# A change to a kernel

A Trainium2 kernel in raw Bass. Each change is traced through the code before it is run; then its result is given, and at the end why.

## The inputs

From the reference program:

~~~python
D_MODEL = 2048
BATCH = 1
SEQ = 256
DEPTH = 1
CHUNK = 64
HEAD_DIM = 64
A_Q_HEADS = D_MODEL // 2 // HEAD_DIM
A_KV_HEADS = A_Q_HEADS // 8
A_GROUP = A_Q_HEADS // A_KV_HEADS
A_WINDOW = 128
A_WINDOW_CHUNKS = A_WINDOW // CHUNK
B_HEADS = D_MODEL // 2 // HEAD_DIM
B_LEFT_CHUNKS = 8
B_REL_CLIP = 256
T5_BUCKETS = 32
T5_MAX_DIST = 128
D_FF = -(-8 * D_MODEL // (3 * 256)) * 256
A_QW = A_Q_HEADS * HEAD_DIM
A_KVW = A_KV_HEADS * HEAD_DIM
B_W = B_HEADS * HEAD_DIM
IN_COLS = A_QW + 2 * A_KVW + 3 * B_W + 2 * D_MODEL
EPS = 1e-6
NEG = -1e30
kernel_name = 'hybrid_swa_sink_chunk_relbias_block'
_drawn_inputs = setup_inputs
def setup_inputs(seed: int = 0) -> dict:
    key = jax.random.key(seed)
    ks = jax.random.split(key, 17)
    def nrm(k, shape, scale):
        return jax.random.normal(k, shape, jnp.float32) * scale
    return {
        'x': nrm(ks[0], (BATCH, SEQ, D_MODEL), 1.0),
        'norm_mix_g': 1.0 + nrm(ks[1], (DEPTH, D_MODEL), 0.02),
        'w_in': nrm(ks[2], (DEPTH, D_MODEL, IN_COLS), D_MODEL ** -0.5),
        'q_norm_a': 1.0 + nrm(ks[3], (DEPTH, HEAD_DIM), 0.02),
        'k_norm_a': 1.0 + nrm(ks[4], (DEPTH, HEAD_DIM), 0.02),
        'sink_a': nrm(ks[5], (DEPTH, A_Q_HEADS), 1.0),
        't5_bias': nrm(ks[6], (T5_BUCKETS, A_Q_HEADS), 0.3),
        'q_norm_b': 1.0 + nrm(ks[7], (DEPTH, HEAD_DIM), 0.02),
        'k_norm_b': 1.0 + nrm(ks[8], (DEPTH, HEAD_DIM), 0.02),
        'rel_bias_b': nrm(ks[9], (DEPTH, B_HEADS, 2 * B_REL_CLIP + 1), 0.3),
        'w_branch_a': nrm(ks[10], (DEPTH, A_QW, D_MODEL), A_QW ** -0.5),
        'w_branch_b': nrm(ks[11], (DEPTH, B_W, D_MODEL), B_W ** -0.5),
        'w_out': nrm(ks[12], (DEPTH, D_MODEL, D_MODEL), D_MODEL ** -0.5),
        'norm_ffn_g': 1.0 + nrm(ks[13], (DEPTH, D_MODEL), 0.02),
        'w_ffn_gate': nrm(ks[14], (DEPTH, D_MODEL, D_FF), D_MODEL ** -0.5),
        'w_ffn_up': nrm(ks[15], (DEPTH, D_MODEL, D_FF), D_MODEL ** -0.5),
        'w_ffn_down': nrm(ks[16], (DEPTH, D_FF, D_MODEL), D_FF ** -0.5),
    }
def setup_inputs(seed=0):
    import zlib
    import numpy as np
    out = dict(_drawn_inputs(seed))
    spreads = {}
    factors = {'norm_mix_g': 8.0,
     'q_norm_a': 8.0,
     'k_norm_a': 8.0,
     'sink_a': 8.0,
     'q_norm_b': 8.0,
     'k_norm_b': 8.0,
     'norm_ffn_g': 3.788}
    for name, (base, spread) in spreads.items():
        noise = np.random.default_rng([zlib.crc32(name.encode()), seed]).standard_normal(out[name].shape)
        drawn = base * np.exp(spread * noise) if base else spread * noise
        out[name] = __import__('jax').numpy.asarray(drawn.astype(out[name].dtype))
    for name, factor in factors.items():
        out[name] = (out[name] * factor).astype(out[name].dtype)
    return out
~~~

## The kernel

This version passes the check below. Parts that the changes do not touch are left out, as marked.

~~~python
from contextlib import ExitStack
import numpy as np
import concourse.bass as bass
from concourse import mybir
F32 = mybir.dt.float32
F32R = mybir.dt.float32r
ACT = mybir.ActivationFunctionType
ALU = mybir.AluOpType
AX = mybir.AxisListType
P = 128
COLS = 512
GROUP = COLS // P
HD = 64
PIECE_KT = 2
CHUNK_KT = 4
# ... lines 16 to 19 left out
UNIT_KT = 4
UNIT = UNIT_KT * COLS
# ... lines 22 to 29 left out
class Job:
    def __init__(self, kind, n, weight, row0, col0, cols, kts, lhs, kt0, pair):
# ... lines 32 to 34 left out
        self.weight, self.row0, self.col0, self.cols = weight, row0, col0, cols
        self.kts, self.pieces = kts, kts // PIECE_KT
        self.lhs, self.kt0 = lhs, kt0
# ... lines 38 to 44 left out
def stepped(a, b, i, deep=True):
    j = Job(a.kind, a.n + (b.n - a.n) * i, a.weight, a.row0, a.col0 + (b.col0 - a.col0) * i, a.cols, a.kts, a.lhs,
            a.kt0, a.pair)
# ... lines 48 to 52 left out
    if a.set is not None:
# ... lines 54 to 56 left out
        j.before = stepped(a.before, b.before, i, False)
    return j
def plan(d, qa, kva, qb):
# ... lines 60 to 63 left out
    def job(kind, n, weight, row0, col0, cols, kts, lhs, kt0, pair=None):
        if pair is None:
            pair = turn[0]
            turn[0] ^= 1
        jobs.append(Job(kind, n, weight, row0, col0, cols, kts, lhs, kt0, pair))
# ... lines 69 to 96 left out
        j.before = last_of.get(j.pair)
# ... lines 98 to 108 left out
class Unit:
    def __init__(self, panel, name, raw, kt0):
        self.panel, self.name, self.raw, self.kt0 = panel, name, raw, kt0
        self.index = self.hi = self.lo = 0
class Panel:
    def __init__(self, n, kind, col, kts, prev):
        self.n, self.kind, self.col, self.kts, self.prev = n, kind, col, kts, prev
        self.block = self.block_slot = self.row = self.down = 0
        self.unit, self.order = {}, []
        self.slot, self.landed = {}, {}
    def add_unit(self, name, raw, kt0):
        self.unit[name] = Unit(self, name, raw, kt0)
    def add_products(self):
# ... lines 122 to 124 left out
        rest = self.kts // UNIT_KT - 2
        for half in range(2):
            for i in range(rest):
                name = f"N{2 * half + i}"
                self.add_unit(name, name, (2 + i) * UNIT_KT)
# ... lines 130 to 140 left out
class Load:
    def __init__(self, panel, name, half, kt0):
        self.panel, self.name, self.half, self.kt0 = panel, name, half, kt0
# ... lines 144 to 147 left out
def plan_panels(kt, ff_cols, d_cols, first_index):
    last_out = Panel(-1, "out", d_cols - 1, kt, None)
    for i in range(kt // UNIT_KT):
        last_out.add_unit(f"O{i}", f"O{i}", i * UNIT_KT)
    panels = []
    def panel(kind, col, kts):
        panels.append(Panel(len(panels), kind, col, kts, panels[-1] if panels else None))
        panels[-1].add_products()
        return panels[-1]
# ... lines 157 to 167 left out
    for p in panels:
        short = p.kind == "down" and p.col == 0 and p.kts < kt
        for name in SHORT_ORDER if short else ORDER if p.n else FIRST_ORDER:
            owner = p.prev if name[-1] == "-" else last_out if name[0] == "O" else p
            if name[0:2] in owner.unit:
                p.order.append(owner.unit[name[0:2]])
        if p is panels[-1]:
            p.order += [p.unit[name] for name in ("N2", "N3") if name in p.unit]
        for u in p.order:
            u.index = index
            index += 1
    return last_out, panels
def plan_splits(units, first_out, pieces):
    hi = [first_out, pieces - 2, pieces, None]
    lo = [first_out, pieces - 2, pieces]
    for u in units:
        if u.panel.n == 1 and hi[-1] is None:
            hi[-1] = pieces
        u.hi = min((i for i in range(HI_SLOTS) if hi[i] is not None), key=lambda i: hi[i])
        u.lo = min(range(LO_SLOTS), key=lambda i: lo[i])
        u.hi_after, u.lo_after = hi[u.hi], lo[u.lo]
        hi[u.hi] = lo[u.lo] = u.index + 1
def plan_loads(units, first_free):
    loads, held, count = [], [None] * QUAD_SLOTS, [0] * QUAD_SLOTS
    needs = {"M1": ("11",), "M5": ("12",), "M6": ("22",), "M2": ("21",)}
    where = {"11": (0, 0), "12": (1, 0), "21": (0, UNIT_KT), "22": (1, UNIT_KT)}
    for u in units:
        for name in needs.get(u.name, (u.name,) if u.name[0] in "NO" else ()):
            half, kt0 = where.get(name) or (int(u.name[1]) // 2 if u.name[0] == "N" else 0, u.kt0)
            loads.append(Load(u.panel, name, half, kt0))
# ... lines 198 to 205 left out
    for load in loads:
        slot = min(range(QUAD_SLOTS), key=lambda i: first_free[i] if held[i] is None else last_use(held[i]))
        load.slot = slot
        if held[slot] is not None:
            load.freed = ("sum", held[slot].panel) if held[slot].name == "11" else ("lo", last_use(held[slot]))
        held[slot] = load
        count[slot] += 1
        load.panel.slot[load.name] = slot
        load.panel.landed[load.name] = 16 * count[slot]
    return loads
def build(nc, x, norm_mix_g, w_in, q_norm_a, k_norm_a, sink_a, t5_bias, q_norm_b, k_norm_b, rel_bias_b,
          w_branch_a, w_branch_b, w_out, norm_ffn_g, w_ffn_gate, w_ffn_up, w_ffn_down, onehot, out):
    _, S, D = x.shape
    T = S // P
    KT = D // P
    NB = D // COLS
# ... lines 222 to 224 left out
    KVH = KVA // HD
# ... lines 226 to 232 left out
    PIECES = jobs[-1].piece0 + jobs[-1].pieces
    last_out, panels = plan_panels(KT, w_ffn_gate.shape[2] // COLS, NB, PIECES)
    units = [u for panel in panels for u in panel.order]
    loads = plan_loads(units, [PIECES - 2 * RAW_SLOTS + 2 * slot + 2 for slot in range(RAW_SLOTS)] + [0, 1])
    SETS = 2 + max(j.set for j in jobs if j.set is not None)
# ... lines 238 to 242 left out
    with ExitStack() as ctx:
# ... lines 244 to 252 left out
        def sem(name):
            return ctx.enter_context(nc.semaphore(name))
# ... lines 255 to 301 left out
        part = at("part", [P, T, 2 * COLS], F32, o_gate)
# ... lines 303 to 336 left out
        bank = [ctx.enter_context(nc.psum_tensor(f"bank{i}", [P, COLS], F32)) for i in range(8)]
        S_BANK, T_BANK = 4, 6
# ... lines 339 to 342 left out
        piece_used = sem("piece_used")
# ... lines 344 to 368 left out
        xT_ready = sem("xT_ready")
        heads_ready = sem("heads_ready")
        q_ss_ready = sem("q_ss_ready")
        q_rs_ready = sem("q_rs_ready")
        heads_normed = sem("heads_normed")
        turned = sem("turned")
        qk_ready = sem("qk_ready")
        v_ready = sem("v_ready")
        scores_ready = sem("scores_ready")
        scores_read = sem("scores_read")
        top_ready = sem("top_ready")
        exp_ready = sem("exp_ready")
        prob_ready = sem("prob_ready")
        prob_turned = sem("prob_turned")
        probT_ready0 = sem("probT_ready0")
        probT_ready1 = sem("probT_ready1")
        o_summed = sem("o_summed")
        o_hi = sem("o_hi")
        o_ready = sem("o_ready")
        ga_ready = sem("ga_ready")
        ga_open = sem("ga_open")
        gb_open = sem("gb_open")
        branch_a_gated = sem("branch_a_gated")
        branch_b_gated = sem("branch_b_gated")
        merged = sem("merged")
        rows_hi = sem("rows_hi")
        mT_ready = sem("mT_ready")
        fT_ready = sem("fT_ready")
        quad_landed = [sem(f"quad_landed{i}") for i in range(QUAD_SLOTS)]
# ... lines 398 to 403 stand in the diff
        q_summed = sem("q_summed")
        m1_copied = sem("m1_copied")
        m5_copied = sem("m5_copied")
        c_seeded = sem("c_seeded")
        e_seeded = sem("e_seeded")
        x21_ready = sem("x21_ready")
        xs_summed = sem("xs_summed")
        xs_hi_ready = sem("xs_hi_ready")
        xs_ready = sem("xs_ready")
        f21_ready = sem("f21_ready")
        fs_summed = sem("fs_summed")
        fs_hi_ready = sem("fs_hi_ready")
        fs_ready = sem("fs_ready")
        h_stored = sem("h_stored")
        evacuated0 = sem("evacuated0")
        evacuated1 = sem("evacuated1")
        out_added0 = sem("out_added0")
        out_added1 = sem("out_added1")
        h_ready = sem("h_ready")
        gate_open = sem("gate_open")
        gate_ready = sem("gate_ready")
        hidden_ready = sem("hidden_ready")
        lhs = {"x": (xT_hi, xT_lo), "o": (oT_hi, oT_lo), "m": (mT_hi, mT_lo)}
        flhs = {"gu": (xT_hi, xT_lo, xs_hi, xs_lo), "down": (fT_hi, fT_lo, fs_hi, fs_lo)}
        def evacuated(j):
            return {"qk": lambda: (heads_ready, j.set + 1), "kv": lambda: (heads_ready, j.set + 1),
                    "v": lambda: (v_ready, j.n + 1), "ga": lambda: (ga_ready, j.n + 1),
                    "gb": lambda: (gb_open, T * (j.n + 1)), "ba": lambda: (branch_a_gated, T * (j.n + 1)),
                    "bb": lambda: (branch_b_gated, T * (j.n + 1)), "out": lambda: (h_ready, j.n + 1)}[j.kind]()
# ... lines 433 to 438 left out
        def columns(j):
            return bass.ds(j.n * COLS, COLS) if not isinstance(j.n, int) else slice(j.n * COLS, (j.n + 1) * COLS)
        def columns_of(n):
            return slice(n * COLS, (n + 1) * COLS)
        def downs_before(panel):
            return len([p for p in panels if p.kind == "down" and p.n < panel.n])
        def hidden_turned(panel):
            return T * panel.col - panel.block - (panel.block_slot > 0)
        def groups(n):
            return bass.ds(n * GROUP, GROUP) if not isinstance(n, int) else slice(n * GROUP, (n + 1) * GROUP)
        def tokens(t):
            return slice(t * P, (t + 1) * P)
# ... lines 451 to 467 left out
        def sums(panel, name):
            return {"P": 3 * panel.n + 1, "R": 3 * panel.n + 2, "Z": 3 * panel.n + 3}[name]
        def a_bank(panel):
            return bank[0]
        def b_bank(panel):
            return bank[1]
        def c_bank(panel):
            return bank[2 + 2 * ((panel.n + 1) % 2)]
        def e_bank(panel):
            return bank[3 + 2 * ((panel.n + 1) % 2)]
        block = ctx.enter_context(nc.Block())
        @block.sync
        def _(sp):
            x_view = x[0].rearrange("(t p) d -> p t d", p=P)
            out_view = out[0].rearrange("(t p) d -> p t d", p=P)
            def load_chunk(j, q):
                c = j.piece0 // 2 + q
                slot = c % RAW_SLOTS
                if c >= RAW_SLOTS:
                    sp.wait_ge(lo_ready, 2 * (c - RAW_SLOTS) + 2 + j.off)
                w = weights[j.weight]
                rows = slice(j.row0 + q * CHUNK_KT * P, j.row0 + (q + 1) * CHUNK_KT * P)
                src = w[0, rows, bass.ds(j.col0, j.cols)].rearrange("(k p) n -> p k n", p=P)
                dst = raw[:, slot, 0:CHUNK_KT * j.cols].rearrange("p (k n) -> p k n", n=j.cols)
                sp.dma_start(dst, src).then_inc(landed[slot], 16)
            def load_first(j, k):
                width = PIECE_KT * P
                cs = slice(k * width, (k + 1) * width)
                sp.dma_start(x_rows[:, :, cs], x_view[:, :, cs]).then_inc(x_landed[k], 16)
                src = weights[j.weight][0, cs, bass.ds(j.col0, j.cols)].rearrange("(k p) n -> p k n", p=P)
                dst = raw[:, k // 2, k % 2 * PIECE_KT * COLS:(k % 2 + 1) * PIECE_KT * COLS]
                sp.dma_start(dst.rearrange("p (k n) -> p k n", n=COLS), src).then_inc(first_landed[k], 16)
            def load_bias(i):
                b, n = i % 2, i // 2
                slot = i % BIAS_SLOTS
                if i >= BIAS_SLOTS:
                    sp.wait_ge(scores_read, i - BIAS_SLOTS + 1)
# ... lines 505 to 510 left out
                for p0, key0, keys in parts:
                    rows = bass.AP(src.tensor, src.offset + 2 * n * pitch + origin + p0 + key0,
                                   [[1, HP], [pitch, 2], [1, keys]])
                    sp.dma_start(bias[p0:p0 + HP, slot, :, key0:key0 + keys], rows).then_inc(bias_landed[slot], 16)
            def do_job(j):
                for q in range(j.pieces // 2):
                    if j.prev is None:
# ... lines 518 to 522 left out
                    if i >= 0 and i // 2 < NATT:
                        if i == 0:
                            sp.wait_ge(table_stored, 16)
                            sp.wait_ge(masks_ready, 1)
                        load_bias(i // 2)
                if j.kind == "bb" and j.first:
                    sp.wait_ge(o_ready, NATT)
                    sp.dma_start(h[:], x_view).then_inc(h_landed, 16)
            sp.dma_start(mix_rows[:], norm_mix_g[0].rearrange("(k p) -> k p", p=P)).then_inc(mix_landed, 16)
            run(sp, do_job)
            def load_quad(load):
                panel, name, slot, freed = load.panel, load.name, load.slot, load.freed
                if freed is None:
                    if slot < RAW_SLOTS:
                        sp.wait_ge(lo_ready, PIECES - 2 * RAW_SLOTS + 2 * slot + 2)
                    else:
                        sp.wait_ge(piece_used, FIRST_OUT)
                elif freed[0] == "sum":
                    sp.wait_ge(sum_ready, sums(freed[1], "Z"))
                else:
                    sp.wait_ge(lo_ready, freed[1] + 1)
                if panel.kind == "out":
                    w, row0, col0 = w_out, load.kt0 * P, panel.col * COLS
                elif panel.kind == "gu":
                    w, row0 = (w_ffn_gate, w_ffn_up)[load.half], load.kt0 * P
                    col0 = panel.col * COLS
                else:
                    w, row0 = w_ffn_down, (panel.row + load.kt0) * P
                    col0 = (2 * panel.col + load.half) * COLS
                src = w[0, row0:row0 + UNIT_KT * P, col0:col0 + COLS].rearrange("(k p) n -> p k n", p=P)
                sp.dma_start(quad[slot][:].rearrange("p (k n) -> p k n", n=COLS), src).then_inc(quad_landed[slot], 16)
            for load in loads:
                load_quad(load)
            last = panels[-1]
            cs = slice(2 * last.col * COLS, 2 * (last.col + 1) * COLS)
            last_gu = [panel for panel in panels if panel.kind == "gu"][-1]
            sp.wait_ge(piece_used, last_gu.index("M3", "M7") + 1)
            sp.wait_ge(out_added0, 16 * (last.down - last.col))
            sp.wait_ge(out_added1, 16 * (last.down - last.col))
# ... lines 562 to 573 stand in the diff
            def in_order(ins):
                steps[0] += 1
                ins.then_inc(pool_step, 1)
                pool.wait_ge(pool_step, steps[0])
            in_order(nc.gpsimd.memset(ident[:], 0.0))
            nc.gpsimd.affine_select(out=ident[:], in_=ident[:], compare_op=ALU.not_equal, fill=1.0, base=0,
                                    pattern=[[-1, P]], channel_multiplier=1).then_inc(ident_ready, 1)
            in_order(nc.gpsimd.memset(minus_half[:], -0.5))
            pool.dma_start(g_rows[0:KT, :], norm_ffn_g[0].rearrange("(k p) -> k p", p=P)).then_inc(g_landed, 16)
            for r, g in enumerate((q_norm_a, k_norm_a, q_norm_b, k_norm_b)):
                pool.dma_start(g_rows[KT + r:KT + r + 1, :],
                              bass.AP(g.tensor, g.offset, [[HD, 1], [0, 2], [1, HD]])).then_inc(g_landed, 16)
            pool.dma_start(sink[:], bass.AP(sink_a.tensor, sink_a.offset, [[0, P], [1, HA]])).then_inc(sink_landed, 16)
            pool.dma_start(t5[:], t5_bias).then_inc(t5_landed, 16)
            pool.dma_start(t5_hot[:], onehot).then_inc(t5_landed, 16)
            def rsqrt(dst, mean, sums, n, width, ready):
                in_order(nc.gpsimd.tensor_scalar(mean, sums, 1.0 / n, EPS, ALU.mult, ALU.add))
                nc.gpsimd.tensor_tensor(dst, mean, minus_half[:, 0:width], ALU.pow).then_inc(ready, 1)
            pool.wait_ge(x_ss_ready, T)
            rsqrt(x_rs[:], x_ms[:], x_ss[:], D, T, x_rs_ready)
            pool.wait_ge(table_copied, 1)
            pool.dma_start(table, table_sb[:]).then_inc(table_stored, 16)
            for j in (j for j in jobs if j.kind in ("qk", "kv")):
                width = T * (j.cols if j.kind == "qk" else KVA) // HD
                pool.wait_ge(q_ss_ready, j.set + 1)
                if j.set:
                    pool.wait_ge(heads_normed, j.set)
                rsqrt(q_rs[:, 0:width], q_ms[:, 0:width], q_ss[:, 0:width], HD, width, q_rs_ready)
            out_view = out[0].rearrange("(t p) d -> p t d", p=P)
            def store_h(n):
                cs = columns_of(n)
                pool.wait_ge(h_ready, n + 1)
                pool.dma_start(out_view[:, :, cs], h[:, :, cs]).then_inc(h_stored, 16)
            for n in range(NB - 1):
                store_h(n)
            def sum_q(panel):
                pool.wait_ge(quad_landed[panel.slot["22"]], panel.landed["22"])
                pool.wait_ge(sum_ready, sums(panel, "P"))
                pool.dma_start(quad[panel.slot["12"]][:], quad[panel.slot["22"]][:],
                               accum_op=ALU.add).then_inc(q_summed, 16)
            def add_out(panel, half):
                evacuated, added = ((evacuated0, out_added0), (evacuated1, out_added1))[half]
                cs = slice((2 * panel.col + half) * COLS, (2 * panel.col + half + 1) * COLS)
                pool.wait_ge(evacuated, T * (panel.down + 1))
                pool.dma_start(out_view[:, :, cs], evac[:], accum_op=ALU.add).then_inc(added, 16)
            for panel in panels:
# ... lines 620 to 625 left out
                if panel.prev is not None and panel.prev.kind == "down":
# ... lines 627 to 629 left out
        def _(act):
            A = nc.scalar.activation
            def split_hi(j, k):
                p = j.piece0 + k
                c = p // 2
                if j.prev is None:
# ... lines 636 to 640 left out
                w = PIECE_KT * j.cols
                A(w_hi[:, p % SPLIT_SLOTS, 0:w], raw[:, c % RAW_SLOTS, (p % 2) * w:(p % 2 + 1) * w],
                  ACT.Copy).then_inc(hi_ready, 1)
            def out_of_psum(j, dst, cols, func=ACT.Copy, scale=x_rs):
                for t in range(T):
                    ins = A(dst(t), bank[2 * j.pair + t][:, cols], func, scale=scale[:, t:t + 1])
# ... lines 647 to 658 left out
            def turned_to_hi(j, dst, at_group):
                act.wait_ge(turned, j.set + 1)
                for t in range(T):
                    A(dst[:, groups(at_group), tokens(t)], bank[T_BANK + t][:].rearrange("p (k s) -> p k s", k=GROUP),
                      ACT.Copy).then_inc(rows_hi, 1)
            def turned_to_heads(j):
# ... lines 665 to 667 left out
                for t in range(T):
                    if j.kind == "kv":
                        dst, kvs = kT_a[:, :, tokens(t)], KVH
                        scale = g_col[:, 2 * KT + 1:2 * KT + 2]
                    else:
                        dst, kvs = qT[:, groups(j.n), tokens(t)], GROUP
                        if j.n < (QA + QB) // COLS:
                            dst = dst[:, :, ::-1]
# ... lines 676 to 679 left out
                    A(dst, bank[T_BANK + t][:, 0:kvs * P].rearrange("p (k s) -> p k s", k=kvs), ACT.Copy,
                      scale=scale).then_inc(qk_ready, 1)
            def follow(j, k):
                if k == 3 and j.kind in ("qk", "kv", "v", "ga", "gb"):
                    act.wait_ge(piece_used, j.piece0 + j.pieces + j.off)
                if j.kind in ("qk", "kv") and k == 3:
# ... lines 686 to 689 left out
                    if j.kind == "qk":
                        out_of_psum(j, lambda t: side_a[:, t, :], slice(0, COLS)).then_inc(heads_ready, 1)
                    else:
                        out_of_psum(j, lambda t: v_a[:, t, :], slice(KVA, 2 * KVA))
                        out_of_psum(j, lambda t: side_a[:, t, 0:KVA], slice(0, KVA)).then_inc(heads_ready, 1)
                if j.kind in ("qk", "kv") and k == 7:
                    turned_to_heads(j)
                if j.kind == "v" and k == 3:
                    act.wait_ge(table_stored, 16)
                    out_of_psum(j, lambda t: v_b[:, t, columns(j)], slice(0, COLS)).then_inc(v_ready, 1)
                if j.kind == "ga" and k == 3:
                    act.wait_ge(x_turned, KT // PIECE_KT)
                    out_of_psum(j, lambda t: gate_a[:, t, columns(j)], slice(0, COLS)).then_inc(ga_ready, 1)
# ... lines 703 to 736 left out
            def copy_probT(i):
                act.wait_ge(prob_turned, i + 1)
                A(probT[:, i % 2, 0, :], bank[T_BANK][:, 0:3 * P], ACT.Copy).then_inc(probT_ready0, 1)
            def split_o(i):
                act.wait_ge(o_summed, i + 1)
                A(oT_hi[:, (i % 2) * PAIRS + i // 2, :], bank[T_BANK][:, 0:S], ACT.Copy).then_inc(o_hi, 1)
            act.wait_ge(ident_ready, 1)
            A(sink_gap[:, 0, :], ident[:, 0:4], ACT.Copy)
            def do_job(j):
                for k in range(j.pieces):
                    if j.prev is None:
# ... lines 748 to 751 left out
                    if j.prev is jobs[0] and k < T:
# ... lines 753 to 756 left out
                    if j.prev is not None:
# ... lines 758 to 765 left out
            def unit_hi(u):
                panel, slot = u.panel, u.panel.slot[u.raw]
                if u.name in ("M5", "M6", "M4"):
                    act.wait_ge(sum_ready, sums(panel, {"M5": "P", "M6": "R", "M4": "Z"}[u.name]))
# ... lines 770 to 774 left out
                if u.hi == HI_SLOTS - 1:
                    act.wait_ge(xT_ready, KT // PIECE_KT + NB)
                A(u_hi[u.hi][:], quad[slot][:], ACT.Copy).then_inc(hi_ready, 1)
            def gate_opened(panel, t):
# ... lines 779 to 788 left out
                A(side_a[:, t, :], (a_bank, b_bank)[t](panel)[:], ACT.Sigmoid, scale=h_rs[:, t:t + 1]).then_inc(gate_open, 1)
            def evacuate(panel, half, t):
                if t == 0:
                    if half:
# ... lines 793 to 797 left out
                if half:
# ... lines 799 to 803 left out
                which = ((a_bank, b_bank), (c_bank, e_bank))[half][t]
                A(evac[:, t, :], which(panel)[:], ACT.Copy).then_inc((evacuated0, evacuated1)[half], 1)
            def copy_m5(panel):
                act.wait_ge(piece_used, panel.unit["M5"].index + 1)
                if panel.n:
                    act.wait_ge(e_seeded, panel.n)
                A(m5, by_group(e_bank(panel)[:]), ACT.Copy).then_inc(m5_copied, 1)
            def copy_m1(panel):
                act.wait_ge(piece_used, panel.unit["M1"].index + 1)
                before = panel.prev
                if before is None:
# ... lines 815 to 819 left out
                A(b_bank(panel)[:], a_bank(panel)[:], ACT.Copy).then_inc(m1_copied, 1)
            def hidden_hi(panel):
                act.wait_ge(turned, SETS + panel.col + 1)
                if panel.block_slot == 0:
                    if panel.block:
                        act.wait_ge(fs_ready, panel.block)
                    A(f21, by_group(bank[T_BANK + 1][:]), ACT.Copy).then_inc(f21_ready, 1)
                for t in range(1 if panel.block_slot == 0 else T):
                    A(fT_hi[:, groups(panel.block_slot), tokens(t)], by_group(bank[T_BANK + t][:]),
# ... lines 829 to 837 left out
            def first_unit(u):
                panel = panels[0]
# ... lines 840 to 852 left out
            def next_unit(panel, u):
# ... lines 854 to 859 left out
                own = u.panel is panel
                if before.kind == "gu":
                    if u.name == "N2" and not own:
# ... lines 863 to 869 left out
                else:
                    if u.name == "N2" and not own:
# ... lines 872 to 877 left out
            for u in panels[0].order:
                first_unit(u)
            for panel in panels[1:]:
                for u in panel.order:
                    next_unit(panel, u)
        @block.vector
        def _(dve):
# ... lines 885 to 890 left out
            def split_lo(j, k):
                p = j.piece0 + k
                dve.wait_ge(hi_ready, p + 1 + j.off)
                w = PIECE_KT * j.cols
# ... lines 895 to 905 left out
            def scale_h(n, sets):
# ... lines 907 to 910 left out
                for t in range(T):
                    ins = V.tensor_tensor(by_group(staged[:, t, :]), by_group(bank[T_BANK + t][:]),
# ... lines 913 to 922 left out
            def turned_to_lo(dst_hi, dst_lo, at_group, sets_before, ready):
                for t in range(T):
                    dve.wait_ge(rows_hi, T * sets_before + t + 1)
                    V.tensor_tensor(dst_lo[:, groups(at_group), tokens(t)],
                                    bank[T_BANK + t][:].rearrange("p (k s) -> p k s", k=GROUP),
# ... lines 928 to 931 left out
            def add_to_h(j, ready):
                for t in range(T):
                    ins = V.tensor_tensor(h[:, t, columns(j)], bank[2 * j.pair + t][:], h[:, t, columns(j)], ALU.add)
                ins.then_inc(ready, 1)
            def follow(j, k):
                if k == 3 and j.kind in ("ba", "bb", "out"):
                    dve.wait_ge(piece_used, j.piece0 + j.pieces + j.off)
                if j.kind in ("qk", "kv"):
                    nh = NH if j.kind == "qk" else KVH
                    heads = head_view(side_a, nh)
                    if k == 3:
# ... lines 943 to 946 left out
                        V.tensor_reduce(q_ss[:, 0:T * nh], head_view(side_b, nh), AX.X, ALU.add)\
# ... lines 948 to 967 left out
                if j.kind == "bb" and k == 3:
# ... lines 969 to 974 left out
                    V.tensor_tensor(staged[:], side_a[:], side_b[:], ALU.add).then_inc(merged, 1)
                if j.kind == "bb" and k == 5:
                    turned_to_lo(mT_hi, mT_lo, j.n, j.n, mT_ready)
                if j.kind == "out":
# ... lines 979 to 983 left out
                    if k == 6:
# ... lines 985 to 988 left out
                        if j.n == 1:
# ... lines 990 to 992 left out
                            V.tensor_tensor(xs[:, 3, :], xs[:, 1, :], staged[:, 0, :], ALU.add).then_inc(xs_summed, 1)
# ... lines 994 to 996 left out
            def softmax_top(i):
# ... lines 998 to 1004 left out
                for e in range(2):
                    for t in range(T):
# ... lines 1007 to 1010 left out
                        ins = V.tensor_tensor_reduce(out=scores_of(prob[:, s], e, t), in0=scores, in1=tile, scale=1.0,
                                                     scalar=start, op0=ALU.add, op1=ALU.max,
# ... lines 1013 to 1022 left out
            def softmax_scale(i):
                s = i % 2
                dve.wait_ge(exp_ready, 5 * (i + 1))
                in_order(V.tensor_tensor(denom[:, s, :], row_sum[:, s, :], sink_exp[:, s, :], ALU.add))
# ... lines 1027 to 1032 left out
            def copy_probT(i):
                dve.wait_ge(prob_turned, i + 1)
                V.tensor_copy(probT[:, i % 2, 1, :], bank[T_BANK + 1][:, 0:3 * P]).then_inc(probT_ready1, 1)
            def split_o(i):
                dve.wait_ge(o_hi, i + 1)
                at_kt = (i % 2) * PAIRS + i // 2
                V.tensor_tensor(oT_lo[:, at_kt, :], bank[T_BANK][:, 0:S], oT_hi[:, at_kt, :].bitcast(F32),
# ... lines 1040 to 1049 left out
            def do_job(j):
                for k in range(j.pieces):
                    if j.prev is None:
                        gained_to_lo(k)
                    split_lo(j, k)
                    if j.prev is None and k == 6:
# ... lines 1056 to 1062 left out
                    if j.prev is not None:
# ... lines 1064 to 1077 left out
            def unit_lo(u):
                dve.wait_ge(hi_ready, u.index + 1)
                dve.wait_ge(piece_used, u.lo_after)
                V.tensor_tensor(u_lo[u.lo][:], quad[u.panel.slot[u.raw]][:], u_hi[u.hi][:].bitcast(F32),
                                ALU.subtract).then_inc(lo_ready, 1)
            def sum_p(panel):
                dve.wait_ge(quad_landed[panel.slot["12"]], panel.landed["12"])
                dst = quad[panel.slot["11"]][:]
                V.tensor_tensor(dst, dst, quad[panel.slot["12"]][:], ALU.add).then_inc(sum_ready, 1)
            def sum_r(panel):
                dve.wait_ge(quad_landed[panel.slot["22"]], panel.landed["22"])
                dst = quad[panel.slot["11"]][:]
                V.tensor_tensor(dst, dst, quad[panel.slot["22"]][:], ALU.add).then_inc(sum_ready, 1)
            def sum_z(panel):
                dst = quad[panel.slot["21"]][:]
                V.tensor_tensor(dst, dst, quad[panel.slot["11"]][:], ALU.add).then_inc(sum_ready, 1)
            def seed_c(panel):
                dve.wait_ge(piece_used, panel.unit["M6"].index + 1)
                two_back = panel.prev.prev if panel.prev is not None else None
                if panel.n == 1:
                    dve.wait_ge(h_ready, NB)
                if two_back is not None and two_back.kind == "down":
                    dve.wait_ge(evacuated1, T * (two_back.down + 1))
                dve.wait_ge(m5_copied, panel.n + 1)
                V.tensor_tensor(by_group(c_bank(panel)[:]), m5, by_group(b_bank(panel)[:]),
                                ALU.subtract).then_inc(c_seeded, 1)
            def seed_e(panel):
                dve.wait_ge(piece_used, panel.unit["M7"].index + 1)
                V.tensor_tensor(by_group(e_bank(panel)[:]), m5, by_group(b_bank(panel)[:]),
                                ALU.subtract).then_inc(e_seeded, 1)
            def gated(panel, t):
                dve.wait_ge(gate_open, T * panel.col + t + 1)
                V.scalar_tensor_tensor(side_a[:, t, :], (a_bank, b_bank)[t](panel)[:], h_rs[:, t:t + 1], side_a[:, t, :],
                                       ALU.mult, ALU.mult).then_inc(gate_ready, 1)
            def hidden(panel, t):
# ... lines 1113 to 1117 left out
                V.scalar_tensor_tensor(side_a[:, t, :], (c_bank, e_bank)[t](panel)[:], h_rs[:, t:t + 1],
                                       side_a[:, t, :], ALU.mult, ALU.mult).then_inc(hidden_ready, 1)
            def hidden_lo(panel):
                top = [bank[T_BANK + t][:] for t in range(T)]
# ... lines 1122 to 1128 left out
                if panel.block_slot == 1:
                    V.tensor_tensor(by_group(fs[:, 0, :]), f21, by_group(top[1]), ALU.subtract)
                    in_order(V.scalar_tensor_tensor(fs[:, 1, :], fs[:, 2, :], -1.0, top[1], ALU.mult, ALU.subtract))
                    V.tensor_tensor(fs[:, 3, :], fs[:, 1, :], top[0], ALU.add).then_inc(fs_summed, 1)
# ... lines 1133 to 1139 left out
            def add_last_to_h():
                dve.wait_ge(piece_used, last_out.unit[f"O{KT // UNIT_KT - 1}"].index + 1)
                for t in range(T):
                    cs = columns_of(NB - 1)
                    ins = V.tensor_tensor(h[:, t, cs], bank[2 + t][:], h[:, t, cs], ALU.add)
                ins.then_inc(h_ready, 1)
            def first_unit(u):
                panel = panels[0]
# ... lines 1148 to 1161 left out
                if u.name == "N0":
                    scale_h(NB - 1, SETS)
                    dve.wait_ge(h_ss_ready, T * NB)
                    V.tensor_reduce(h_sum[:], h_ss[:], AX.X, ALU.add).then_inc(h_sum_ready, 1)
# ... lines 1166 to 1170 left out
            def next_unit(panel, u):
                before = panel.prev
                gu = before.kind == "gu"
                own = u.panel is panel
                unit_lo(u)
                if u.name == "M1":
                    sum_p(panel)
                    if gu:
                        gated(before, 0)
                if u.name == "M5" and gu:
                    gated(before, 1)
                if u.name == "N3" and not own or u.name == "M5" and "N3" not in before.unit:
                    sum_r(panel)
                if u.name == "M2":
                    sum_z(panel)
                    if gu:
                        hidden(before, 0)
                if u.name == "M7":
                    if gu:
                        hidden(before, 1)
                    seed_c(panel)
                if u.name == "M3":
                    seed_e(panel)
                if gu and (u.name == "N1" or u.name == "M3" and "N1" not in panel.unit):
                    hidden_lo(before)
                if u.name == "M4" and gu and before.block_slot == 1:
                    forms_lo(before)
            for u in panels[0].order:
                first_unit(u)
# ... lines 1200 to 1217 stand in the diff
            turn = nc.tensor.transpose
            def turn_x(i):
                pe.wait_ge(x_landed[i], 16)
                if i >= 4:
                    pe.wait_ge(xT_ready, i - 3)
                for c in range(2):
                    for t in range(T):
                        col = (2 * i + c) * P
                        ins = turn(bank[4 + i % 4][:, c * S + t * P:c * S + (t + 1) * P], x_rows[:, t, col:col + P],
                                   ident[:])
                ins.then_inc(x_turned, 1)
            def spin(n):
                for _ in range(n):
                    turn(bank[7][:, 0:P], ident[:], ident[:])
            def turn_set(j):
                pe.wait_ge(*staged_for(j))
                src = h[:, :, columns(j)] if j.kind == "out" else staged
                for t in range(T):
                    for g in range(KVH if j.kind == "kv" else GROUP):
                        ins = turn(bank[T_BANK + t][:, g * P:(g + 1) * P], src[:, t, g * P:(g + 1) * P], ident[:])
                ins.then_inc(turned, 1)
            def scores(i):
                b, n = i % 2, i // 2
                if i == 0:
                    pe.wait_ge(qk_ready, T * (3 * PAIRS // GROUP + 1))
                else:
                    pe.wait_ge(scores_read, i)
                for t in (1, 0):
                    for e in range(2):
                        rows = slice(e * HD, (e + 1) * HD)
                        keys = slice(0, (t + 1) * P)
                        k = qT[rows, 2 * PAIRS + n, keys] if b else kT_a[rows, 2 * n // (HA // KVH), keys]
                        dst = bank[S_BANK + e][:, 0:2 * P] if t else bank[S_BANK + e][:, 2 * P:3 * P]
                        ins = M(dst, qT[rows, b * PAIRS + n, tokens(t)], k, start=True, stop=True)
                ins.then_inc(scores_ready, 1)
            def turn_probs(i):
# ... lines 1254 to 1256 left out
                for e in range(2):
                    for c in range(3):
                        cs = slice(c * P, (c + 1) * P)
                        ins = turn(bank[T_BANK + e][:, cs], prob[:, i % 2, e, cs], ident[:])
                ins.then_inc(prob_turned, 1)
            def values(i):
# ... lines 1263 to 1267 left out
                for e in range(2):
                    rows = slice(e * HD, (e + 1) * HD)
                    v, col = (v_b, (2 * n + e) * HD) if b else (v_a, 2 * n // (HA // KVH) * HD)
                    keys0, keys1 = v[:, 0, col:col + HD], v[:, 1, col:col + HD]
                    part = probT[:, i % 2, e, :].rearrange("p (c s) -> p c s", c=3)
                    M(bank[T_BANK][rows, 0:2 * P].rearrange("p (t s) -> p t s", t=T), keys0, part[:, ::-2, ::-1],
                      start=True, stop=False)
                    ins = M(bank[T_BANK][rows, P:2 * P], keys1, part[:, 1, ::-1], start=False, stop=True)
# ... lines 1276 to 1282 left out
            def multiply(j, k):
                p = j.piece0 + k
                hi, lo = lhs[j.lhs]
                pe.wait_ge(lo_ready, p + 1 + j.off)
                if j.prev is None:
                    pe.wait_ge(xT_ready, k + 1)
                for q in range(PIECE_KT):
# ... lines 1290 to 1292 left out
                    w = slice(q * j.cols, (q + 1) * j.cols)
                    for t in range(T):
                        sums = bank[2 * j.pair + t][:, 0:j.cols]
                        x_hi, x_lo = hi[:, j.kt0 + kt, tokens(t)], lo[:, j.kt0 + kt, tokens(t)]
                        M(sums, x_hi, w_hi[:, p % SPLIT_SLOTS, w], start=kt == 0, stop=False)
                        M(sums, x_lo, w_hi[:, p % SPLIT_SLOTS, w], start=False, stop=False)
                        ins = M(sums, x_hi, w_lo[:, p % SPLIT_SLOTS, w], start=False, stop=kt == j.kts - 1)
# ... lines 1300 to 1304 left out
            spin(SPINS[1])
            turn_x(0)
            spin(SPINS[2])
            turn_x(1)
            spin(SPINS[3])
            pe.wait_ge(g_ready, 1)
            def do_job(j):
                if j.before is not None:
                    pe.wait_ge(*evacuated(j.before))
                elif j.pair == 1:
                    pe.wait_ge(table_copied, 1)
                for k in range(j.pieces):
                    a = att_step(j, k, 0)
                    if a >= 0 and a % 2 == 0 and a // 2 < NATT:
                        scores(a // 2)
                    multiply(j, k)
                    if j.prev is None and k + 2 < j.pieces:
                        turn_x(k + 2)
                    if j.prev is None and k == 5:
                        pe.wait_ge(g_landed, 16 * 5)
                        pe.wait_ge(t5_landed, 32)
                        turn(bank[2][:, REL:REL + NG - KT], g_rows[:], ident[0:NG - KT, 0:NG - KT])
                        M(bank[2][0:HA, 0:REL], t5[:], t5_hot[:], start=True, stop=True).then_inc(table_made, 1)
                    if j.prev is not None and j.prev.set is not None:
                        if k == (4 if j.prev.kind in ("qk", "kv") else 1):
                            turn_set(j.prev)
                        if k == j.pieces - 1:
                            pe.wait_ge(*set_read(j.prev))
# ... lines 1333 to 1345 stand in the diff
                return (lambda k: hi[:, kt0 + k, tokens(t)]), (lambda k: lo[:, kt0 + k, tokens(t)])
            def own(panel, kt0, t):
                return rows_of(flhs[panel.kind][0:2], kt0, t)
            def combined(panel, f):
                hi, lo = flhs[panel.kind][2:4]
                return (lambda k: hi[:, f, k * P:(k + 1) * P]), (lambda k: lo[:, f, k * P:(k + 1) * P])
            def left_ready(panel, group):
                if panel.kind == "gu":
                    pe.wait_ge(xT_ready, KT // PIECE_KT + group + 1)
                else:
                    pe.wait_ge(fT_ready, T * (panel.row // GROUP + group + 1) - panel.block - 1)
            def turn_hidden(panel):
                pe.wait_ge(hidden_ready, T * (panel.col + 1))
                if panel.col:
                    pe.wait_ge(fT_ready, hidden_turned(panel))
                    pe.wait_ge(f21_ready, panel.block + (panel.block_slot > 0))
                else:
                    pe.wait_ge(scaled_ready, NB)
                for t in range(T):
                    for g in range(GROUP):
                        ins = turn(bank[T_BANK + t][:, g * P:(g + 1) * P], side_a[:, t, g * P:(g + 1) * P], ident[:])
                ins.then_inc(turned, 1)
            def turn_h(n):
                pe.wait_ge(h_ready, n + 1)
                pe.wait_ge(scaled_ready, n)
                for t in range(T):
                    for g in range(GROUP):
                        c0 = n * COLS + g * P
                        ins = turn(bank[T_BANK + t][:, g * P:(g + 1) * P], h[:, t, c0:c0 + P], ident[:])
                ins.then_inc(turned, 1)
            def out_unit(u):
                pe.wait_ge(lo_ready, u.index + 1)
                if u.kt0 == 0:
                    pe.wait_ge(h_ready, NB - 2)
                for t in range(T):
                    ins = product(u, bank[2 + t], *rows_of((mT_hi, mT_lo), u.kt0, t), u.kt0 == 0)
                ins.then_inc(piece_used, 1)
            def unit(u):
# ... lines 1384 to 1386 left out
                if u.name == "M1":
                    if before is None:
# ... lines 1389 to 1394 left out
                    ins = product(u, a_bank(panel), *own(panel, 0, 0), True)
                if u.name == "M5":
                    two_back = before.prev if before is not None else None
                    if panel.n == 1:
                        pe.wait_ge(h_ready, NB)
                    if two_back is not None and two_back.kind == "gu":
                        pe.wait_ge(hidden_ready, T * (two_back.col + 1))
                    elif two_back is not None:
                        pe.wait_ge(evacuated1, T * (two_back.down + 1))
                    if panel.kind == "gu":
                        pe.wait_ge(xs_ready, 1)
                    else:
                        pe.wait_ge(fs_ready, panel.block + 1)
                    ins = product(u, e_bank(panel), *combined(panel, 0), True)
                if u.name == "M6":
                    pe.wait_ge(m1_copied, panel.n + 1)
                    ins = product(u, b_bank(panel), *combined(panel, 1), False)
                if u.name == "M2":
                    left_ready(panel, 1)
                    ins = product(u, a_bank(panel), *own(panel, UNIT_KT, 0), False)
                if u.name == "M7":
                    pe.wait_ge(c_seeded, panel.n + 1)
                    ins = product(u, b_bank(panel), *combined(panel, 2), False)
                if u.name == "M3":
                    pe.wait_ge(c_seeded, panel.n + 1)
                    ins = product(u, c_bank(panel), *combined(panel, 3), False)
                if u.name == "M4":
                    pe.wait_ge(e_seeded, panel.n + 1)
                    ins = product(u, b_bank(panel), *own(panel, UNIT_KT, 1), False)
                if u.name in ("N0", "N1", "N2", "N3"):
                    left_ready(panel, u.kt0 // GROUP)
                    top, bottom = (a_bank, b_bank) if u.name in ("N0", "N1") else (c_bank, e_bank)
                    ins = product(u, top(panel), *own(panel, u.kt0, 0), False)
                    if u.index == panel.a_done:
                        ins.then_inc(a_summed, 1)
# ... lines 1430 to 1436 stand in the diff
                    out_unit(u)
                else:
                    unit(u)
                if u.name == "M1":
                    turn_h(NB - 2)
                if u.name == "M2":
                    turn_h(NB - 1)
            for panel in panels[1:]:
                for u in panel.order:
                    unit(u)
                    if u.name == "M2" and panel.prev.kind == "gu":
                        turn_hidden(panel.prev)
_INS = ["x", "norm_mix_g", "w_in", "q_norm_a", "k_norm_a", "sink_a", "t5_bias", "q_norm_b", "k_norm_b", "rel_bias_b",
        "w_branch_a", "w_branch_b", "w_out", "norm_ffn_g", "w_ffn_gate", "w_ffn_up", "w_ffn_down"]
def t5_one_hot(buckets=32, max_dist=128):
    rel = np.arange(REL) - ORIGIN
    nb = buckets // 2
    exact = nb // 2
    n = np.abs(rel)
    large = exact + (np.log(np.maximum(n, 1) / exact) / np.log(max_dist / exact) * (nb - exact)).astype(np.int32)
    bucket = (rel > 0) * nb + np.where(n < exact, n, np.minimum(large, nb - 1))
    return (np.arange(buckets)[:, None] == bucket[None, :]).astype(np.float32)
def kernel(**inputs):
    import concourse.bacc as bacc
    from concourse.bass_utils import run_bass_kernel_spmd
    nc = bacc.Bacc("TRN2", target_bir_lowering=False, num_devices=1)
    arrays, args = {}, []
    for name in _INS + ["onehot"]:
# ... lines 1465 to 1471 left out
~~~

## The check

Each version is built for the chip and then run in the instruction-level simulator with its race detector on. The run must end, and the outputs must be finite and agree with the reference within bounds. A version can fail by a data race, a semaphore race, a deadlock, NaN or inf, wrong values, a read of memory that it has not written, or a refusal by the build. The simulator fills memory that was never written with NaN and refuses most reads of bytes that still belong to an earlier tile.

## Change 1, to the kernel above

~~~diff
--- before.py
+++ after.py
@@ -398,6 +398,8 @@
         sum_ready = sem("sum_ready")
         a_summed = sem("a_summed")
         c_summed = sem("c_summed")
+        e_left_summed = sem("e_left_summed")
+        e_left_added = sem("e_left_added")
         part_landed = sem("part_landed")
         tail_ready = sem("tail_ready")
         out_stored = sem("out_stored")
@@ -562,12 +564,15 @@
             sp.dma_start(part[:], out_view[:, :, cs]).then_inc(part_landed, 16)
             sp.wait_ge(tail_ready, 2)
             sp.dma_start(out_view[:, :, cs][:, :, 0:COLS], part[:, :, 0:COLS]).then_inc(out_stored, 16)
-            for t in range(T):
-                sp.wait_ge(tail_ready, 3 + t)
-                sp.dma_start(out_view[:, t, cs][:, COLS:], part[:, t, COLS:]).then_inc(out_stored, 16)
+            sp.wait_ge(tail_ready, 3)
+            sp.dma_start(out_view[:, 0, cs][:, COLS:], part[:, 0, COLS:]).then_inc(out_stored, 16)
+            for q in range(2):
+                right = slice(COLS + q * COLS // 2, COLS + (q + 1) * COLS // 2)
+                sp.wait_ge(tail_ready, 4 + q)
+                sp.dma_start(out_view[:, 1, cs][:, right], part[:, 1, right]).then_inc(out_stored, 16)
             sp.wait_ge(out_added0, 16 * last.down)
             sp.wait_ge(out_added1, 16 * last.down)
-            sp.wait_ge(out_stored, 48)
+            sp.wait_ge(out_stored, 64)
         @block.gpsimd
         def _(pool):
             steps = [0]
@@ -1200,18 +1205,26 @@
             for panel in panels[1:]:
                 for u in panel.order:
                     next_unit(panel, u)
-            def add_part(half, t):
-                which = ((a_bank, b_bank), (c_bank, e_bank))[half][t]
-                dst = part[:, t, half * COLS:(half + 1) * COLS]
-                V.tensor_tensor(dst, which(panels[-1])[:], dst, ALU.add).then_inc(tail_ready, 1)
+            def add_part(half, t, col0=0, cols=COLS):
+                sums = ((a_bank, b_bank), (c_bank, e_bank))[half][t](panels[-1])
+                if cols < COLS and col0 == 0:
+                    sums = bank[T_BANK]
+                dst = part[:, t, half * COLS + col0:half * COLS + col0 + cols]
+                V.tensor_tensor(dst, sums[:, col0:col0 + cols], dst, ALU.add).then_inc(tail_ready, 1)
+            left = part[:, 1, COLS:COLS + COLS // 2]
             dve.wait_ge(part_landed, 16)
+            dve.wait_ge(e_seeded, panels[-1].n + 1)
+            V.tensor_tensor(left, e_bank(panels[-1])[:, 0:COLS // 2], left, ALU.add).then_inc(e_left_added, 1)
             dve.wait_ge(piece_used, max(panels[-1].a_done, panels[-1].b_done) + 1)
             add_part(0, 0)
             add_part(0, 1)
             dve.wait_ge(c_summed, panels[-1].n + 1)
             add_part(1, 0)
+            dve.wait_ge(e_left_summed, 1)
+            dve.wait_ge(e_left_added, 1)
+            add_part(1, 1, 0, COLS // 2)
             dve.wait_ge(piece_used, panels[-1].c_done + 1)
-            add_part(1, 1)
+            add_part(1, 1, COLS // 2, COLS // 2)
         @block.tensor
         def _(pe):
             M = nc.tensor.matmul
@@ -1333,13 +1346,14 @@
                     if a >= 0 and 1 <= a // 2 <= NATT:
                         (values if a % 2 else turn_probs)(a // 2 - 1)
             run(pe, do_job)
-            def product(u, dst, a_hi, a_lo, start):
+            def product(u, dst, a_hi, a_lo, start, col0=0, cols=COLS):
                 hi, lo = u_hi[u.hi], u_lo[u.lo]
+                sums = dst[:, col0:col0 + cols]
                 for k in range(UNIT_KT):
-                    w = slice(k * COLS, (k + 1) * COLS)
-                    M(dst[:], a_hi(k), hi[:, w], start=start and k == 0, stop=False, skip_group_check=True)
-                    M(dst[:], a_lo(k), hi[:, w], start=False, stop=False, skip_group_check=True)
-                    ins = M(dst[:], a_hi(k), lo[:, w], start=False, stop=k == UNIT_KT - 1, skip_group_check=True)
+                    w = slice(k * COLS + col0, k * COLS + col0 + cols)
+                    M(sums, a_hi(k), hi[:, w], start=start and k == 0, stop=False, skip_group_check=True)
+                    M(sums, a_lo(k), hi[:, w], start=False, stop=False, skip_group_check=True)
+                    ins = M(sums, a_hi(k), lo[:, w], start=False, stop=k == UNIT_KT - 1, skip_group_check=True)
                 return ins
             def rows_of(tiles, kt0, t):
                 hi, lo = tiles
@@ -1430,7 +1444,13 @@
                     if u.index == panel.c_done:
                         ins.then_inc(c_summed, 1)
                     pe.wait_ge(e_seeded, panel.n + 1)
-                    ins = product(u, bottom(panel), *own(panel, u.kt0, 1), False)
+                    if u is panels[-1].order[-1]:
+                        half = COLS // 2
+                        product(u, bank[T_BANK], *own(panel, u.kt0, 1), True, 0, half).then_inc(e_left_summed, 1)
+                        pe.wait_ge(e_left_added, 1)
+                        ins = product(u, bottom(panel), *own(panel, u.kt0, 1), False, half, half)
+                    else:
+                        ins = product(u, bottom(panel), *own(panel, u.kt0, 1), False)
                 ins.then_inc(piece_used, 1)
             for u in panels[0].order:
                 if u.name[0] == "O":
~~~

### Trace

1. The hunks, in order.
 - Two semaphores are added, `e_left_summed` and `e_left_added`.
 - The sync tail stores half 1 of row tile 1 in two 256-column DMAs, with thresholds 3, 4 and 5 on `tail_ready`, and a final `out_stored` of 64.
 - The vector tail gains an early add of `e_bank` columns 0:256 into `part[:, 1, 512:768]`; `add_part` takes a column range and substitutes `bank[T_BANK]` (bank 6) for the left piece.
 - `product` takes `col0` and `cols`.
 - The very last unit writes its bottom-left half to bank 6 with a start, waits for `e_left_added`, then writes its right half to `e_bank`.

2. Which unit is last? `D_FF` is 22*256 = 5632, so there are 11 gate/up columns of 512 and 44 contraction tiles. With `KT` = 16, a full block holds four gate/up columns, and 11 divides into two fours and a three. There are 11 gu panels and 3*4 = 12 down panels, 23 in all, so the last has n = 22. The lines that order the blocks are left out, though cutting in steps of four leaves the three at the end. For 12 tiles `rest = self.kts // UNIT_KT - 2` is 1 and the names are `N0` and `N2` only, so `order[-1]` is `N2`.

3. Banks for n = 22: `(22 + 1) % 2` = 1, so `c_bank` is bank 4 and `e_bank` is bank 5. Banks 0 and 1 are a and b. Bank 6 is in neither c/e pair, so the new destination does not fall on a live accumulator.

4. Does the early vector read of bank 5 meet a matmul write? The writers of `e_bank` in one panel are `M5` (start), then the vector write in `seed_e`, then the N2/N3 bottom products. `M5` is complete before the seed, because `copy_m5` waits for its `piece_used`, and `seed_e` itself waits for `M7`. After the seed only `N2` remains in a 12-tile panel. Its first access to bank 5 now follows `pe.wait_ge(e_left_added, 1)`. The vector read is ordered after its own seed by `dve.wait_ge(e_seeded, panels[-1].n + 1)`, value 23. The semaphore matters, since the Trainium skill, page "VectorE: DVE Perf Modes", says the pipeline drain does not make a same-engine read-after-write safe. No concurrent access to bank 5 is left under that shape.

5. Would a 16-tile last panel differ? There `N2` would write bank 5 before `N3`, and the early read, held only by `e_seeded` and `unit_lo` waits three units back (three lo slots), would be unordered with it. The deciding lines are left out. The split by fours points to 12 tiles, so this remains a residual doubt.

6. Is bank 6 free when `N2` starts on it? Its last prior writer is `turn_hidden` for the last gu panel, read by `hidden_hi` and `hidden_lo`. `left_ready(panel, u.kt0 // GROUP)` with `kt0` = 8 asks for `fT_ready` of 2*(8 + 2 + 1) - 2 - 1 = 19. Per block, slot 0 gives one count and the others two: 5 + 2*8 - 2 = 19, namely 3*1 + 8*2. All hidden columns have therefore been turned to lo, and the lo step subtracts the hi copy, so both readers have finished. The exact increments sit in omitted lines, but the count agrees.

7. Accumulation bits. Bank 6: the first matmul has `start and k == 0`, so it clears that bank and overwrites columns 0:256; the later eleven add. The clear covers only bank 6, as the PSUM page of the Trainium skill states for the whole 2 KiB bank. Bank 5 right half: no start; the columns 256:512 had their bits set by `M5` over 512 columns, and the vector seed leaves bits alone. So the right half adds onto the seed.

8. Operand slices: `w = slice(k * COLS + col0, k * COLS + col0 + cols)`. For k = 0: 0:256 and 256:512. For k = 3: 1536:1792 and 1792:2048, inside the 2048-wide unit. With defaults the slice is the old one. A 256-column fp32 output stays in one bank.

9. Arithmetic. Left = landed part + bank 5 left (seed) + bank 6 (last unit). Right = landed part + bank 5 right, seed plus last unit. Each contribution appears once. `add_part(1, 1, 0, 256)` selects bank 6 because `cols < COLS and col0 == 0`; `add_part(1, 1, 256, 256)` keeps bank 5.

10. Read-after-write of `left` on the vector engine: the second add of the same `part` bytes waits `e_left_added` 1, posted by the first. It also waits `e_left_summed`, posted by the last left matmul; page "TensorE: Matmul & The Clock Gate" says matmuls complete in program order. The right add waits for `piece_used` of `c_done` + 1. While vector reads bank 6, the tensor engine writes bank 5.

11. Can the new waits form a cycle? Tensor waits for `e_left_added`; vector needs `part_landed`; sync needs `piece_used` of the last gu's M3/M7 and `out_added0/1` of 16*(11 - 3) = 128, all for earlier panels. All loads were issued before. The vector engine has passed every `unit_lo` by then, so tensor owes it nothing before `part_landed`. The wait for a_done/b_done comes after `e_left_added` is posted, so it cannot block the post. The chain ends.

12. Stores: `tail_ready` rises 1, 2 (half 0), 3 (row 0 of half 1), 4 (left), 5 (right). Sync waits 2, 3, 4, 5 match. The early add does not increment it. DMAs number four, giving 64. The left store reads 512:768 while the right add writes 768:1024; they are disjoint. All increments of each new semaphore come from one engine, one each.

13. Operands: each vector add has one PSUM and one SBUF input with an SBUF output, legal. Forecast: the change should pass. The riskiest access is the early read of bank 5, closed by `e_seeded` before it and `pe.wait_ge(e_left_added, 1)` after it, provided the last block is the short one. Failing that, an unordered bank 5 access would come first.

Verdict before the run: it passes the check (chance of passing: 82 in 100).

### Result

The version passed the check. It also gave the right result on a Trainium2 chip.

## Why change 1 passed

A near version failed with a data race:

~~~text
PsumBankConflict: PSUM bank conflict (core 0): DVE READ(bank5) and the earlier PE WRITE(bank5) both use PSUM bank 5, partitions 0-31, and nothing orders them: the earlier instruction is PE instruction #5867 and engine DVE is only synchronized with PE instructions through #5855.
Prior Instruction I-10758 :  PE Matmult out=[dt.float32@bank5_set+256:[[512, 128], [1, 256]]] in=[dt.float32r@u_lo0_63_set+1792:[[2048, 128], [1, 256]], dt.float32r@fT_hi_76_set+2944:[[4096, 128], [1, 128]]] start_tensor_calc=False stop_tensor_calc=True tile_size=(128, 128) tile_position=(0, 0)  update:S[piece_used]++1
[cut]
~~~

From that version to this one:

~~~diff
--- before.py
+++ after.py
@@ -400,4 +400,5 @@
         c_summed = sem("c_summed")
         e_left_summed = sem("e_left_summed")
+        e_left_added = sem("e_left_added")
         part_landed = sem("part_landed")
         tail_ready = sem("tail_ready")
@@ -1206,8 +1207,13 @@
                     next_unit(panel, u)
             def add_part(half, t, col0=0, cols=COLS):
-                which = ((a_bank, b_bank), (c_bank, e_bank))[half][t]
+                sums = ((a_bank, b_bank), (c_bank, e_bank))[half][t](panels[-1])
+                if cols < COLS and col0 == 0:
+                    sums = bank[T_BANK]
                 dst = part[:, t, half * COLS + col0:half * COLS + col0 + cols]
-                V.tensor_tensor(dst, which(panels[-1])[:, col0:col0 + cols], dst, ALU.add).then_inc(tail_ready, 1)
+                V.tensor_tensor(dst, sums[:, col0:col0 + cols], dst, ALU.add).then_inc(tail_ready, 1)
+            left = part[:, 1, COLS:COLS + COLS // 2]
             dve.wait_ge(part_landed, 16)
+            dve.wait_ge(e_seeded, panels[-1].n + 1)
+            V.tensor_tensor(left, e_bank(panels[-1])[:, 0:COLS // 2], left, ALU.add).then_inc(e_left_added, 1)
             dve.wait_ge(piece_used, max(panels[-1].a_done, panels[-1].b_done) + 1)
             add_part(0, 0)
@@ -1216,4 +1222,5 @@
             add_part(1, 0)
             dve.wait_ge(e_left_summed, 1)
+            dve.wait_ge(e_left_added, 1)
             add_part(1, 1, 0, COLS // 2)
             dve.wait_ge(piece_used, panels[-1].c_done + 1)
@@ -1440,5 +1447,6 @@
                     if u is panels[-1].order[-1]:
                         half = COLS // 2
-                        product(u, bottom(panel), *own(panel, u.kt0, 1), False, 0, half).then_inc(e_left_summed, 1)
+                        product(u, bank[T_BANK], *own(panel, u.kt0, 1), True, 0, half).then_inc(e_left_summed, 1)
+                        pe.wait_ge(e_left_added, 1)
                         ins = product(u, bottom(panel), *own(panel, u.kt0, 1), False, half, half)
                     else:
~~~

The dangerous place is bank 5, the `e_bank` of the last panel. A PSUM bank belongs to one engine at a time: the Trainium skill's PSUM page says two engines on one bank and quadrant collide even at disjoint columns, and the checker's message applies the same rule.

In the near version the last unit wrote both halves to `bottom(panel)`. The left half posted `e_left_summed`, the vector engine then read bank 5 for `add_part(1, 1, 0, COLS // 2)`, and the tensor engine was meanwhile writing the right half. The message shows this: the prior write is `bank5_set+256:[[512, 128], [1, 256]]`, the read is `DVE READ(bank5)`, and DVE is synchronized only through #5855, twelve matmuls before #5867. One half product is 4 × 3 = 12 matmuls.

This version sends the left product to `bank[T_BANK]`, bank 6, with a start. The seed in bank 5's left half is added earlier, after `dve.wait_ge(e_seeded, panels[-1].n + 1)`, and the right half is held by `pe.wait_ge(e_left_added, 1)`. The later vector read of bank 5 waits for `piece_used`. So the vector read of bank 6 overlaps only writes to bank 5. Bank 6's earlier readers are likely finished by the `fT_ready` wait in `left_ready`; their increments are partly left out.

The trace in hindsight. Steps 4, 7 and 10 decided it: the early read sits between `e_seeded` and `e_left_added`, the left product starts afresh in bank 6, and the halves lie in separate banks while both engines work.

Step 2 is false in "3*4 = 12 down panels, 23 in all, so the last has n = 22": a down panel covers two 512-column blocks, as `col0 = (2 * panel.col + load.half) * COLS` shows, so there are 3 × 2 = 6 down panels, 17 panels in all, and the last has n = 16. The error carries into step 3 (n = 22), step 4 (value 23, which should be 17) and step 11 (16*(11 - 3) = 128, which should be 16 × (5 - 1) = 64). The verdict does not change: n + 1 is odd either way, so `c_bank` is bank 4, `e_bank` is bank 5, and step 3 is right that bank 6 is in neither pair.

Step 2 guessed the block order and step 6 rests on left-out increments of `fT_ready`. Step 5 left open whether the last panel has 16 tiles, where `N2` would write bank 5 before `N3`; the message's operand `fT_hi_76_set+2944` is 11 × 256 + 128, hence tile 11 (`kt0` = 8 plus k = 3) at row tile 1 in a 256-wide layout, the last tile of a 12-tile panel. That settles the doubt, since a 16-tile last panel would end on tile 15.

To carry over. When one accumulator's product is split so that a vector read overlaps the remaining matmuls, check that the read and the remaining writes use different PSUM banks, since disjoint columns of one bank still collide; then check that the moved half gets a start and its seed is added exactly once.
